# A change to a kernel

A Trainium2 kernel in Tile. Each change is traced through the code before it is run; then its result is given, and at the end why.

## The inputs

From the reference program:

~~~python
D_MODEL = 1024
BATCH = 1
SEQ = 512
DEPTH = 2
DEC_BATCH = 8
DEC_SEQ = 4
PAST_LEN = 1024
PAGE_SIZE = 128
N_A_LAYERS = DEPTH // 2
N_B_LAYERS = DEPTH - N_A_LAYERS
SSM_INNER = 2 * D_MODEL
SSM_HEAD_DIM = 64
SSM_HEADS = SSM_INNER // SSM_HEAD_DIM
SSM_GROUPS = 4
SSM_HEADS_PER_GROUP = SSM_HEADS // SSM_GROUPS
SSM_STATE = 128
CONV_WIDTH = 4
CONV_DIM = SSM_INNER + 2 * SSM_GROUPS * SSM_STATE
SSM_CHUNK = 128
SSM_IN_DIM = SSM_INNER + CONV_DIM + SSM_HEADS
ATT_HEAD_DIM = 128
KV_HEADS = D_MODEL // ATT_HEAD_DIM
WINDOWS = (128, 512, 2048)
DILATIONS = (1, 4, 16)
N_DIL_GROUPS = len(WINDOWS)
Q_HEADS = N_DIL_GROUPS * KV_HEADS
Q_WIDTH = Q_HEADS * ATT_HEAD_DIM
ATT_WIDTH = KV_HEADS * ATT_HEAD_DIM
B_IN_DIM = Q_WIDTH + ATT_WIDTH
WINDOW_MAX = max(WINDOWS)
N_BUCKETS = 32
MAX_DISTANCE = WINDOW_MAX
NORM_EPS = 1e-5
NEG_INF = -1e30
kernel_name = "yoco_ssd_dilated_window_step"
_drawn_inputs = setup_inputs
def setup_inputs(seed: int = 0) -> dict:
    key = jax.random.key(seed)
    ks = jax.random.split(key, 24)
    nrm = jax.random.normal
    f32 = jnp.float32
    n_old = min(WINDOW_MAX, PAST_LEN)
    dt0 = jnp.exp(jax.random.uniform(ks[0], (N_A_LAYERS, SSM_HEADS), f32)
                  * (math.log(0.1) - math.log(0.001)) + math.log(0.001))
    return {
        "x_prompt": nrm(ks[1], (BATCH, SEQ, D_MODEL), f32),
        "x_sample": nrm(ks[2], (DEC_BATCH, DEC_SEQ, D_MODEL), f32),
        "state_ssm": 0.5 * nrm(ks[3], (N_A_LAYERS, DEC_BATCH, SSM_HEADS, SSM_HEAD_DIM, SSM_STATE), f32),
        "state_conv": nrm(ks[4], (N_A_LAYERS, DEC_BATCH, CONV_WIDTH - 1, CONV_DIM), f32),
        "cache_kv": nrm(ks[5], (DEC_BATCH, n_old, 2, KV_HEADS, ATT_HEAD_DIM), f32),
        "a_norm": 1.0 + 0.02 * nrm(ks[6], (N_A_LAYERS, D_MODEL), f32),
        "a_w_in": nrm(ks[7], (N_A_LAYERS, D_MODEL, SSM_IN_DIM), f32) * D_MODEL ** -0.5,
        "a_conv_w": nrm(ks[8], (N_A_LAYERS, CONV_WIDTH, CONV_DIM), f32) * CONV_WIDTH ** -0.5,
        "a_conv_b": 0.02 * nrm(ks[9], (N_A_LAYERS, CONV_DIM), f32),
        "a_dt_bias": dt0 + jnp.log(-jnp.expm1(-dt0)),
        "a_A_log": jnp.log(jax.random.uniform(ks[10], (N_A_LAYERS, SSM_HEADS), f32, 1.0, 16.0)),
        "a_D": 1.0 + 0.02 * nrm(ks[11], (N_A_LAYERS, SSM_HEADS), f32),
        "a_gate_norm": 1.0 + 0.02 * nrm(ks[12], (N_A_LAYERS, SSM_INNER), f32),
        "a_w_out": nrm(ks[13], (N_A_LAYERS, SSM_INNER, D_MODEL), f32) * SSM_INNER ** -0.5,
        "rel_bias": 0.5 * nrm(ks[14], (N_BUCKETS, Q_HEADS), f32),
        "kv_norm": 1.0 + 0.02 * nrm(ks[15], (D_MODEL,), f32),
        "w_kv": nrm(ks[16], (D_MODEL, 2 * ATT_WIDTH), f32) * D_MODEL ** -0.5,
        "b_norm": 1.0 + 0.02 * nrm(ks[17], (N_B_LAYERS, D_MODEL), f32),
        "b_w_in": nrm(ks[18], (N_B_LAYERS, D_MODEL, B_IN_DIM), f32) * D_MODEL ** -0.5,
        "b_w_out": nrm(ks[19], (N_B_LAYERS, ATT_WIDTH, D_MODEL), f32) * ATT_WIDTH ** -0.5,
        "final_norm": 1.0 + 0.02 * nrm(ks[20], (D_MODEL,), f32),
    }
def setup_inputs(seed=0):
    import zlib
    import numpy as np
    out = dict(_drawn_inputs(seed))
    spreads = {}
    factors = {'a_D': 5.432, 'a_gate_norm': 4.046, 'kv_norm': 2.857, 'b_norm': 8.0, 'final_norm': 2.95}
    for name, (base, spread) in spreads.items():
        noise = np.random.default_rng([zlib.crc32(name.encode()), seed]).standard_normal(out[name].shape)
        drawn = base * np.exp(spread * noise) if base else spread * noise
        out[name] = __import__('jax').numpy.asarray(drawn.astype(out[name].dtype))
    for name, factor in factors.items():
        out[name] = (out[name] * factor).astype(out[name].dtype)
    return out
~~~

## The kernel

This version passes the check below. Parts that the changes do not touch are left out, as marked.

~~~python
import math
from contextlib import ExitStack
import numpy as np
import concourse.bacc as bacc
import concourse.bass as bass
import concourse.tile as tile
from concourse import mybir
from concourse._compat import with_exitstack
from concourse.masks import make_identity
F32 = mybir.dt.float32
F32R = mybir.dt.float32r
AF = mybir.ActivationFunctionType
ALU = mybir.AluOpType
AX = mybir.AxisListType
D = 1024
SEQ = 512
NB = 8
TS = 4
T = SEQ + NB * TS
HA = 256
HB = T - HA
KD = D // 128
NH = 32
HP = 64
NG = 4
NST = 128
INNER = 2048
CONV = 3072
NCT = CONV // 128
ATH = 8
PAST = 1024
NU = 640
SK = NU + TS
V0N = 32 * 63
V1N = 160
VN = V0N + 2 * V1N
EPS = 1e-5
NEG = -1e30
SLAB = 13
Z_AT = {1: range(2, 4), 2: range(4, 6), 3: range(6, 16)}
IN_ORDER = []
for _g in range(4):
    IN_ORDER += [("x", 16 + _g), ("x", 20 + _g)] + [("x", 4 * _g + _i) for _i in range(4)]
    if _g == 0:
        IN_ORDER[3:3] = [("z", 0), ("z", 1)]
    IN_ORDER += [("z", _i) for _i in Z_AT.get(_g, ())]
OCN = 1
POOL_A = (0, 1, 2, 3)
POOL_B = (0, 1, 2)
PRO, OFF, PACE = 9, 8, (57, 62, 64, 44)
LA, FA, FB = 2, 14, 15
def _bucket(dist):
    n = np.maximum(dist, 0)
    nf = np.maximum(n, 1).astype(np.float32)
    large = 16 + (np.log(nf / np.float32(16.0)) / np.float32(math.log(2048 / 16)) * np.float32(16.0)).astype(np.int32)
    return np.where(n < 16, n, np.minimum(large, 31))
def _one_hot(dist, valid):
    oh = np.zeros((33, dist.size), np.float32)
    d = np.where(valid, dist, 0).reshape(-1)
    v = valid.reshape(-1)
    col = np.arange(d.size)
    oh[_bucket(d)[v], col[v]] = 1.0
    oh[32, col[~v]] = 1.0
    return oh
def _union():
    low = np.arange(512)
    return np.concatenate([low[low % 16 < TS], np.arange(512, PAST)])
def _bias_one_hots():
# ... lines 69 to 81 left out
    for dil, nw in ((1, 128), (4, 128), (16, 128)):
        for t in range(TS):
            dd = PAST + t - pos
            smp.append(_one_hot(dd, (dd >= 0) & (dd % dil == 0) & (dd // dil <= nw)))
    return np.concatenate(parts, 1), np.stack(smp, 1)
def _consts():
# ... lines 88 to 112 left out
):
    nc = tc.nc
    dma = nc.sync.dma_start
    pinned = [False]
    def pin(ins):
        if pinned[0]:
            tc.keep_in_program_order(ins)
    hold = tc.keep_in_program_order
    def mm(*a, **k):
        pin(nc.tensor.matmul(*a, **k))
    def transpose(*a):
        pin(nc.tensor.transpose(*a))
    const = ctx.enter_context(tc.tile_pool(name="const", bufs=1))
    slab = ctx.enter_context(tc.tile_pool(name="slab", bufs=SLAB))
    wpool = ctx.enter_context(tc.tile_pool(name="wpool", bufs=2))
    psum = ctx.enter_context(tc.tile_pool(name="psum", bufs=1, space=bass.MemoryType.PSUM))
    dram = ctx.enter_context(tc.tile_pool(name="dram", bufs=1, space=bass.MemoryType.DRAM))
    def half(name, dt=F32, shape=(128, 4, T)):
        return slab.tile(list(shape), dt, name=name, tag="s")
    def pj(name, cols=512):
        return psum.tile([128, cols], F32, name=name, tag="pj", bufs=3)
    def pss(name, shape=(128, 512)):
        return psum.tile(list(shape), F32, name=name, tag="ss", bufs=5)
    def f32(ap):
        return ap.bitcast(F32)
    x_t = [half("x0"), half("x1")]
    gn = const.tile([128, 56], F32, name="gn")
# ... lines 140 to 142 left out
    ident = const.tile([128, 128], F32, name="ident")
    make_identity(nc, ident)
    ones = const.tile([128, 128], F32, name="ones")
    nc.vector.memset(ones, 1.0)
    inv = const.tile([128, 2], F32, name="inv")
    nc.vector.memset(inv[:, 0:1], 1.0 / D)
    nc.vector.memset(inv[:, 1:2], 0.25 / INNER)
    inv_d, inv_i = inv[:, 0:1], inv[:, 1:2]
    epst = const.tile([128, 1], F32, name="epst")
    nc.vector.memset(epst, EPS)
    warm = const.tile([128, 1], F32, name="warm")
    nc.scalar.activation(warm, epst, AF.Sqrt)
    csts = const.tile([128, 166], F32, name="csts")
    nc.gpsimd.dma_start(csts, cst)
    tri, smask, sel, hls = csts[:, 0:128], csts[:, 128:144], csts[:, 144:160], csts[:, 160:166]
    def fetch_w(src):
        raw = wpool.tile([128, 8, 128], F32, name="wraw", bufs=3)
        dma(raw, src)
        return raw
    def split_w(raw, both=None, lo_eng=nc.vector, fixed=False):
        if both is None:
            hi = wpool.tile([128, 8, 128], F32R, name="whi", bufs=2)
            lo = wpool.tile([128, 8, 128], F32R, name="wlo", bufs=2)
        else:
            hi, lo = both[:, 0], both[:, 1]
        a = nc.scalar.activation(hi, raw, AF.Copy)
        b = lo_eng.tensor_tensor(lo, raw, f32(hi), op=ALU.subtract)
        if fixed:
            hold(a)
            hold(b)
        return hi, lo
    def load_w(src, both=None, lo_eng=nc.vector):
        raw = fetch_w(src)
        with tc.high_priority():
            return split_w(raw, both, lo_eng)
    def hi_lo_rows(out, src, c, rows=128):
        nc.scalar.activation(out, src, AF.Copy, scale=hls[0:rows, c + 1:c + 2])
        nc.vector.scalar_tensor_tensor(out, src, hls[0:rows, c:c + 1], f32(out), op0=ALU.mult, op1=ALU.add)
    def thrice(dst, src):
        nc.gpsimd.tensor_copy(dst[:, :, 0:3 * TS].rearrange("p b (r c) -> p b r c", r=3),
                              src.rearrange("p (b c) -> p b c", c=TS)[:, :, None, :].to_broadcast([128, src.shape[1] // TS, 3, TS]))
    def proj_steps(p, ws, act_h, act_l, c0, c1, k0=0, k1=None):
        n = len(ws) * 8
        o = p[:, 0:c1 - c0]
        for k in range(k0, n if k1 is None else k1):
            hi, lo = ws[k // 8]
            ah, al = act_h[k // 4][:, k % 4, c0:c1], act_l[k // 4][:, k % 4, c0:c1]
            mm(o, hi[:, k % 8, :], ah, start=k == 0, stop=False)
            yield
            mm(o, hi[:, k % 8, :], al, start=False, stop=False)
            yield
            mm(o, lo[:, k % 8, :], ah, start=False, stop=k == n - 1)
            yield
    def full(*a, **k):
        for _ in proj_steps(*a, **k):
            pass
    BLK = (0, 128, 256, 384, T - 128)
    def ms_add(ms, sq, inv, first, last):
        for b, c0 in enumerate(BLK):
            mm(ms[:, b:b + 1], sq[:, c0:c0 + 128], inv, start=first and b == 0, stop=last, skip_group_check=True)
    def rstd_of(ms):
        sd = const.tile([128, 5], F32, name="sd", bufs=2)
# ... lines 205 to 215 left out
        rs = const.tile([128, T], F32, name="rstd", tag="rstd", bufs=2)
# ... lines 217 to 219 left out
    def rstd_fin(ms, n, b0s, dg, scale=1.0, later=False, keep=lambda ins: ins):
        nb = len(b0s)
        sd = const.tile([128, 5], F32, name="sd", bufs=2)
# ... lines 223 to 228 left out
        def spread():
            rp = pss("rp")
            mm(rp[:, 0:n], ones, dg[:, 0:n], start=True, stop=True)
            return rp
        return spread if later else spread()
    h1d = dram.tile([128, KD, T], F32, name="h1d")
    bvd = dram.tile([8, 32, VN], F32, name="bvd")
    bsd = dram.tile([8, 3, TS, SK], F32, name="bsd")
    acd = dram.tile([128, 128], F32, name="acd")
    ecd = dram.tile([128, 128], F32, name="ecd")
    asd = dram.tile([NH, 32], F32, name="asd")
    esd = dram.tile([NH, 32], F32, name="esd")
    eld = dram.tile([12, NH], F32, name="eld")
    vnd = dram.tile([NB, TS, ATH, 128], F32, name="vnd")
    def dap(t, off, ap):
        a = t[:]
        return bass.AP(tensor=a.tensor, offset=a.offset + off, ap=ap)
    actx = ExitStack()
    wk = actx.enter_context(tc.tile_pool(name="wk_a", bufs=2))
    ac = actx.enter_context(tc.tile_pool(name="ac", bufs=1))
    def tt(name, cols=T):
        return wk.tile([128, cols], F32, name=name, tag="t", bufs=4)
# ... lines 251 to 258 left out
    wd = wk.tile([128, 8, 32], F32, name="wd", bufs=1)
    dma(wd, w_dt)
    dcs = ac.tile([128, 2], F32, name="dcs")
# ... lines 262 to 265 left out
    cvp = ac.tile([128, NCT, 5], F32, name="cvp")
    dma(cvp, convp)
    scv = ac.tile([128, NCT, NB, 3], F32, name="scv")
    dma(scv, sconv)
    dsk = ac.tile([128, 16], F32, name="dsk")
    dma(dsk, dskip)
    cvo = ac.tile([128, NCT, 27], F32, name="cvo")
    sqx = [half("sqx0"), half("sqx1")]
    def x_square(i, c0, c1):
        hold(nc.scalar.activation(sqx[i][:, :, c0:c1], x_t[i][:, :, c0:c1], AF.Square))
    def x_sum(i, c0, c1):
        sq = sqx[i][:, :, c0:c1]
        hold(nc.vector.tensor_tensor(sq[:, 0:2], sq[:, 0:2], sq[:, 2:4], op=ALU.add))
        hold(nc.vector.tensor_tensor(sq[:, 0], sq[:, 0], sq[:, 1], op=ALU.add))
    def x_means(ms, i, c0, c1, one=False):
        n = c1 - c0
        b0s = [min(128 * b, n - 128) for b in range((n + 127) // 128)]
        for b, b0 in enumerate(b0s):
            mm(ms[:, b:b + 1], sqx[i][:, 0, c0 + b0:c0 + b0 + 128], inv_d, start=i + b == 0, stop=one or i == 1,
               skip_group_check=True)
        return ms, n, b0s
    def evac(o, p, rs):
        if rs is None:
            nc.scalar.copy(o, p)
        else:
            hold(nc.vector.tensor_tensor(o, p, rs, op=ALU.mult))
    def by_row(t, c0):
        return t[:, c0:c0 + NB * TS].rearrange("p (b c) -> p b c", c=TS)
    def conv_in(ti, pa, rs=None):
        cb = tt("cb", 3 + SEQ + NB * 7)
        cs = cb[:, 3 + SEQ:].rearrange("p (b c) -> p b c", c=7)
        nc.gpsimd.memset(cb[:, 0:3], 0.0)
        nc.gpsimd.tensor_copy(cs[:, :, 0:3], scv[:, ti])
        evac(cb[:, 3:3 + HA], pa[:, 0:HA], None if rs is None else rs[:, 0:HA])
        return cb, cs
    def conv_in2(cbs, pb, rs=None):
        cb, cs = cbs
        evac(cb[:, 3 + HA:3 + SEQ], pb[:, 0:SEQ - HA], None if rs is None else rs[:, HA:SEQ])
        evac(cs[:, :, 3:7], by_row(pb, SEQ - HA), None if rs is None else by_row(rs, SEQ))
    first = [16, 20, 0]
    def part(t, k, c0, c1):
        return t[k // 4][:, k % 4, c0:c1]
    def raw_high(k0, k1, c0, c1):
        for k in range(k0, k1):
            hold(nc.scalar.activation(part(x_h, k, c0, c1), part(x_t, k, c0, c1), AF.Copy, scale=g_a[:, k:k + 1]))
    def raw_low(k0, k1, c0, c1):
        for k in range(k0, k1):
            hold(nc.vector.scalar_tensor_tensor(part(x_l, k, c0, c1), part(x_t, k, c0, c1), g_a[:, k:k + 1],
                                                f32(part(x_h, k, c0, c1)), op0=ALU.mult, op1=ALU.subtract))
    def x_mul(k0, k1, c0, c1):
        for k in range(k0, k1):
            xk = part(x_t, k, c0, c1)
            hold(nc.vector.scalar_tensor_tensor(xk, xk, g_a[:, k:k + 1], rs_x[:, c0:c1], op0=ALU.mult, op1=ALU.mult))
    def x_high(c0, c1):
        for k in range(KD):
            hold(nc.scalar.activation(part(x_h, k, c0, c1), part(x_t, k, c0, c1), AF.Copy))
    def x_low(c0, c1, pool):
        for k in range(KD):
            hold((nc.gpsimd if k in pool else nc.vector).tensor_tensor(
                part(x_l, k, c0, c1), part(x_t, k, c0, c1), f32(part(x_h, k, c0, c1)), op=ALU.subtract))
    def passes(p, w, c0, c1, one=True, two=True, low_last=False):
        hi, lo = w
        o = p[:, 0:c1 - c0]
        second, third = ((lo, x_h), (hi, x_l)) if low_last else ((hi, x_l), (lo, x_h))
        for k in range(KD if one else 0):
            mm(o, hi[:, k, :], part(x_h, k, c0, c1), start=k == 0, stop=False)
            mm(o, second[0][:, k, :], part(second[1], k, c0, c1), start=False, stop=False)
        for k in range(KD if two else 0):
            mm(o, third[0][:, k, :], part(third[1], k, c0, c1), start=False, stop=k == KD - 1)
    def sums_of(c0, c1):
        ms = pss("ms")
        for i in range(2):
            sums = x_means(ms, i, c0, c1)
        return sums
    dga, dgb = tt("dgx"), tt("dgx")
    rs_x = const.tile([128, T], F32, name="rstd", tag="rstd", bufs=2)
# ... lines 342 to 392 left out
    tok = ac.tile([128, 6, 3, NH], F32, name="tok")
    dec = ac.tile([128, 12, NH], F32, name="dec")
    nega = ac.tile([128, 1], F32, name="nega")
    dp = [None]
    def dt_proj():
        dp[0] = pss("dp")
        for k in range(KD):
            for j in range(4):
                xk = x_t[k // 4][:, k % 4, :]
                o = dp[0][32 * j:32 * j + 32]
                mm(o[:, 0:128], wd[:, k, :], xk[:, 128 * j:128 * j + 128], start=k == 0, stop=False, skip_group_check=True)
                mm(o[:, 128:136], wd[:, k, :], xk[:, SEQ + 8 * j:SEQ + 8 * j + 8], start=False, stop=k == KD - 1,
                   skip_group_check=True)
    def dt_chain():
# ... lines 407 to 437 left out
        dma(dec, dap(eld, 0, [[0, 128], [1, 12 * NH]]))
        nc.gpsimd.memset(pads, 0.0)
        for i, s in enumerate((t2, t0, t4)):
            for r in range(2):
# ... lines 442 to 456 left out
    def conv(ti, pa, pb, out):
        cbs = conv_in(ti, pa)
        conv_in2(cbs, pb)
        conv_out(ti, cbs, out)
    def conv_out(ti, cbs, out):
        cb, cs = cbs
        nc.gpsimd.tensor_copy(cvo[:, ti, 0:3], cb[:, SEQ:SEQ + 3])
        nc.gpsimd.tensor_copy(cvo[:, ti, 3:27].rearrange("p (b c) -> p b c", c=3), cs[:, :, 4:7])
        n = SEQ + NB * 7
        o = tt("co", n)
# ... lines 467 to 474 left out
    def samp(a):
        v = a[:, SEQ + 3:SEQ + 4]
        return bass.AP(tensor=v.tensor, offset=v.offset, ap=[v.ap[0], [7, NB], [1, TS]])
    def bc(ap, n):
        return ap[:, :, None].to_broadcast([ap.shape[0], ap.shape[1], n])
    BT, CT = half("BT"), half("CT")
# ... lines 481 to 483 left out
    ssq = ac.tile([128, T], F32, name="ssq")
    def conv_dst(ti):
        if ti >= 16:
            return (BT if ti < 20 else CT)[:, ti % 4, :]
        if ti % 4 == 0:
            xs_t[ti // 4] = half("xs")
        return xs_t[ti // 4][:, ti % 4, :]
    def conv_tile(ti, w):
        pa, pb = pj("pa"), pj("pb")
        yield from proj_steps(pa, [w], x_h, x_l, 0, HA)
        yield from proj_steps(pb, [w], x_h, x_l, HA, T)
        conv(ti, pa[:, 0:HA], pb[:, 0:HB], conv_dst(ti))
    def z_part(g, i, th, p, c0, c1):
        p = p[:, 0:c1 - c0]
        nc.scalar.activation(th[:, c0:c1], p, AF.Tanh, scale=0.5)
        nc.vector.scalar_tensor_tensor(uz_t[g][:, i, c0:c1], th[:, c0:c1], 1.0, p, op0=ALU.add, op1=ALU.mult)
    def z_tile(zi, w):
        g, i = zi // 4, zi % 4
        if i == 0:
            uz_t[g] = half("uz")
        th = tt("zth")
        for c0, c1 in ((0, HA), (HA, T)):
            p = pj("pa" if c0 == 0 else "pb")
            yield from proj_steps(p, [w], x_h, x_l, c0, c1)
            z_part(g, i, th, p, c0, c1)
        z_done[g] = i + 1
        if g in v_done:
            gate_mul_a(g, i)
    def gate_skip(g):
        v, xs = v_t[g], xs_t[g]
        for i in range(4):
            vi = v[:, i, :]
            nc.vector.scalar_tensor_tensor(vi, xs[:, i, :], dsk[:, 4 * g + i:4 * g + i + 1], vi, op0=ALU.mult, op1=ALU.add)
        v_done.add(g)
        for i in range(z_done.get(g, 0)):
            gate_mul_a(g, i)
    def gate_mul_a(g, i):
        vi, uz = v_t[g][:, i, :], uz_t[g][:, i, :]
        last = g == 3
        (nc.vector if last else nc.gpsimd).tensor_tensor(vi, vi, uz, op=ALU.mult)
        if g == 0 and i == 0:
            nc.scalar.activation(ssq, vi, AF.Square)
            return
        sq = tt("sq")
        nc.scalar.activation(sq, vi, AF.Square)
        if last and i == 3:
            sq_last.append(sq)
        else:
            nc.gpsimd.tensor_tensor(ssq, ssq, sq, op=ALU.add)
    sq_last = []
    grp = {}
    def ssm_chunk(g, c):
        if c == 0:
            v_t[g] = half("v")
            grp[g] = {"st": None}
        xs, v, G = xs_t[g], v_t[g], grp[g]
        hs = slice(8 * g, 8 * g + 8)
        cc = slice(c * 128, (c + 1) * 128)
        m_t = wk.tile([128, 8, 128], F32, name="m", bufs=2)
        dma(m_t, dap(acd, (32 * c + 8 * g) * 128, [[0, 128], [128, 8], [1, 128]]))
        for h in range(8):
            nc.scalar.activation(m_t[:, h, :], m_t[:, h, :], AF.Relu, scale=-1.0,
                                 bias=tok[:, c, 0, 8 * g + h:8 * g + h + 1])
        nc.scalar.activation(m_t, m_t, AF.Exp, scale=-1.0)
        cbp = pss("cbp")
        transpose(cbp[:, 128:256], BT[:, g, cc], ident)
        mm(cbp[:, 0:128], BT[:, g, cc], CT[:, g, cc], start=True, stop=True)
        xp = pss("xp", (128, 4, 128))
        for i in range(4):
            transpose(xp[:, i, :], xs[:, i, cc], ident)
        bt = wk.tile([128, 128], F32, name="btok")
        nc.scalar.copy(bt, cbp[:, 128:256])
        xph = xp.rearrange("p a (h d) -> p (a h) d", d=HP)
        xdt = wk.tile([128, 8, HP], F32, name="xdt", tag="xd", bufs=3)
        nc.vector.tensor_tensor(xdt, xph, bc(tok[:, c, 1, hs], HP), op=ALU.mult)
        xdd = wk.tile([128, 8, HP], F32, name="xdd", tag="xd", bufs=3)
        nc.vector.tensor_tensor(xdd, xph, bc(tok[:, c, 2, hs], HP), op=ALU.mult)
        cbm = wk.tile([128, 128], F32, name="cbm")
        nc.vector.tensor_tensor(cbm, cbp[:, 0:128], tri, op=ALU.mult)
        nc.vector.tensor_tensor(m_t, m_t, cbm[:, None, :].to_broadcast([128, 8, 128]), op=ALU.mult)
        ea = None
        if c:
            ea = wk.tile([128, 4, 128], F32, name="ea", bufs=1)
            for s in range(2):
                dma(ea[64 * s:64 * s + 64], dap(ecd, (32 * c + 8 * g + s) * 128, [[0, 64], [256, 4], [1, 128]]))
        yield
        csp = pss("csp", (128, 8, HP))
        mm(csp.rearrange("p a b -> p (a b)"), bt, xdd.rearrange("p a b -> p (a b)"), start=True, stop=True)
        st = G["st"]
        sn = wk.tile([128, 8, HP], F32, name="st")
        if c:
            nc.gpsimd.tensor_tensor(sn, st, bc(dec[:, c, hs], HP), op=ALU.mult)
            nc.vector.tensor_tensor(sn, csp, sn, op=ALU.add)
            yo = pss("yo", (128, 4, 128))
            for i in range(4):
                mm(yo[:, i, :], st[:, 2 * i:2 * i + 2, :].rearrange("p a b -> p (a b)"), CT[:, g, cc],
                   start=True, stop=True)
            nc.vector.tensor_tensor(ea, yo, ea, op=ALU.mult)
        else:
            nc.scalar.copy(sn, csp)
        G["st"] = sn
        yd = pss("yd", (128, 4, 128))
        for i in range(4):
            for s in range(2):
                mm(yd[64 * s:64 * s + 64, i, :], xdt[:, 2 * i + s, :], m_t[:, 2 * i + s, :], start=True, stop=True)
        if c == 0:
            nc.scalar.copy(v[:, :, cc], yd)
        else:
            nc.vector.tensor_tensor(v[:, :, cc], yd, ea, op=ALU.add)
        if c == 3:
            nc.scalar.dma_start(ssmP[:, 512 * g:512 * g + 512], sn.rearrange("p a b -> p (a b)"))
    def ssm_quad(g, q):
        xs, v, G = xs_t[g], v_t[g], grp[g]
        hs = slice(8 * g, 8 * g + 8)
        if q == 0:
            bp = wk.tile([128, 2, 4, 32], F32, name="bp", bufs=1)
            cp = wk.tile([128, 2, 4, 32], F32, name="cp", bufs=1)
            nc.gpsimd.memset(bp, 0.0)
            thrice(bp.rearrange("p q j c -> p (q j) c"), BT[:, g, SEQ:T])
            nc.gpsimd.memset(cp, 0.0)
            nc.gpsimd.tensor_copy(cp.rearrange("p q j c -> p (q j) c")[:, :, 0:TS],
                                  CT[:, g, SEQ:T].rearrange("p (b c) -> p b c", c=TS))
            as_ = wk.tile([128, 8, 32], F32, name="as", bufs=1)
            dma(as_, dap(asd, 8 * g * 32, [[0, 128], [32, 8], [1, 32]]))
            es = wk.tile([128, 4, 32], F32, name="es", bufs=1)
# ... lines 609 to 614 left out
        for jp in range(2):
            s_t.append(wk.tile([128, 2, 512], F32, name="s0", bufs=2))
            dma(s_t[jp], s0[g, :, 4 * q + 2 * jp:4 * q + 2 * jp + 2, :])
        xpd = wk.tile([128, 4, 4, 32], F32, name="xpd", bufs=1)
        nc.gpsimd.memset(xpd, 0.0)
        for i in range(4):
            thrice(xpd[:, i], xs[:, i, SEQ + 16 * q:SEQ + 16 * q + 16])
# ... lines 622 to 631 left out
        bt = wk.tile([128, 128], F32R, name="btr", bufs=1)
        hi_lo_rows(bt, cbp[:, 128:256], 0)
        cbm = wk.tile([128, 16], F32, name="cbs")
        with tc.high_priority():
            nc.vector.tensor_tensor(cbm, cbp[:, 0:16], smask, op=ALU.mult)
        yos = wk.tile([128, 512], F32, name="yos", bufs=1)
        nc.scalar.copy(yos, yo)
        xph = xp.rearrange("p a (h d) -> p (a h) d", d=HP)
        xdt = wk.tile([128, 8, HP], F32, name="xdt", tag="xd", bufs=3)
        with tc.high_priority():
            nc.vector.tensor_tensor(xdt, xph, bc(tok[:, 4 + q, 1, hs], HP), op=ALU.mult)
        xdd = wk.tile([128, 8, HP], F32, name="xdd", tag="xd", bufs=3)
        with tc.high_priority():
            nc.vector.tensor_tensor(xdd, xph, bc(tok[:, 4 + q, 2, hs], HP), op=ALU.mult)
        xr = wk.tile([128, 8, HP], F32R, name="xr", bufs=1)
        hi_lo_rows(xr, xdd, 2)
        ms = wk.tile([128, 8, 16], F32, name="ms")
        nc.vector.tensor_tensor(ms, as_[:, :, sq_], bc(tok[:, 4 + q, 0, hs], 16), op=ALU.subtract)
        nc.vector.tensor_scalar(ms, ms, 0.0, None, op0=ALU.min)
# ... lines 651 to 664 left out
        tmp = wk.tile([128, 4, 4, TS], F32, name="ytmp")
# ... lines 666 to 669 left out
        def update(j):
            up = pss("up", (128, 8, HP))
            mm(up.rearrange("p a b -> p (a b)"), bt[32 * j:32 * j + 32, :],
               xr[32 * j:32 * j + 32].rearrange("p a b -> p (a b)"), start=True, stop=True)
            sv = s_t[j // 2][:, j % 2, :].rearrange("p (a b) -> p a b", b=HP)
            nc.vector.tensor_tensor(sv, up, sv, op=ALU.add)
            if j % 2:
                nc.scalar.dma_start(ssmS[g, :, 4 * q + j - 1:4 * q + j + 1, :], s_t[j // 2])
# ... lines 678 to 681 left out
    def v_split(g, i):
        gg = g_gate[:, 4 * g + i:4 * g + i + 1]
        if i == 0:
            v_h[g], v_l[g] = half("vh", F32R), half("vl", F32R)
        nc.scalar.activation(v_h[g][:, i, :], v_t[g][:, i, :], AF.Copy, scale=gg)
        nc.vector.scalar_tensor_tensor(v_l[g][:, i, :], v_t[g][:, i, :], gg, f32(v_h[g][:, i, :]),
                                       op0=ALU.mult, op1=ALU.subtract)
    v_h, v_l = [None] * 4, [None] * 4
    def filler_a():
        nxt = load_w(w_in[5])
        for i, (kind, t) in enumerate(IN_ORDER):
            if i < 5:
                continue
            w = nxt
            if i + 1 < len(IN_ORDER):
                nxt = load_w(w_in[i + 1])
            yield from (conv_tile if kind == "x" else z_tile)(t, w)
            if kind == "x" and t == 3:
                yield from tok_transposes()
            if kind == "z" and t in (13, 14):
                for j in range(4):
                    v_split(t - 13, j)
    def run(n):
        for _ in range(n):
            if next(fill, 0) == 0:
                return
    units = [(f, (g, i)) for g in range(4) for f, i in
             ((ssm_chunk, 0), (ssm_chunk, 1), (ssm_quad, 0), (ssm_chunk, 2), (ssm_chunk, 3), (ssm_quad, 1))]
    conv_in2(cbs[2], pb2, rs_x)
# ... lines 711 to 728 left out
    live = []
    for u in range(len(units) + 1):
        pace = PACE[min(u, len(units) - 1) // 6]
        if u < len(units):
            live.append(units[u][0](*units[u][1]))
            next(live[u])
        run(pace // 2)
        if u:
            next(live[u - 1], 0)
            run(pace - pace // 2)
            next(live[u - 1], 0)
            if u == len(units):
                run(10000)
            if u % 6 == 0:
# ... lines 743 to 747 left out
    for g in (2, 3):
        for i in range(4):
            v_split(g, i)
    ms = pss("ms")
    actx.close()
    bctx = ExitStack()
    wk = bctx.enter_context(tc.tile_pool(name="wk_b", bufs=2))
    h1 = [wk.tile([128, 4, T], F32, name=f"h1_{i}", bufs=1) for i in range(2)]
    def perm(ap, n):
        return ap.rearrange("p (n i r) -> p n r i", n=n, r=4)
    def blk(ap, n):
        return ap.rearrange("p (n r i) -> p n r i", n=n, r=4)
    h_h = [half("hh0", F32R), half("hh1", F32R)]
    h_l = [half("hl0", F32R), half("hl1", F32R)]
    hss = wk.tile([128, T], F32, name="hss", bufs=1)
    sqs = [None]
    def h1_tile(m, pa, pb):
        xk = wk.tile([128, T], F32, name="xk", bufs=2)
        dma(xk, xT[:, m, :])
        hm = h1[m // 4][:, m % 4, :]
        nc.vector.tensor_tensor(blk(hm[:, 0:HA], 2), perm(pa[:, 0:HA], 2), perm(rs_v[:, 0:HA], 2), op=ALU.mult)
        nc.vector.tensor_tensor(blk(hm[:, HA:SEQ], 2), perm(pb[:, 0:SEQ - HA], 2), perm(rs_v[:, HA:SEQ], 2), op=ALU.mult)
        nc.vector.tensor_tensor(hm[:, SEQ:T], pb[:, SEQ - HA:HB], rs_v[:, SEQ:T], op=ALU.mult)
        nc.vector.tensor_tensor(blk(hm[:, 0:SEQ], 4), blk(hm[:, 0:SEQ], 4), perm(xk[:, 0:SEQ], 4), op=ALU.add)
        nc.vector.tensor_tensor(hm[:, SEQ:T], hm[:, SEQ:T], xk[:, SEQ:T], op=ALU.add)
        hh, hl = h_h[m // 4][:, m % 4, :], h_l[m // 4][:, m % 4, :]
        nc.scalar.activation(hh, hm, AF.Copy, scale=g_kv[:, m:m + 1])
        nc.vector.scalar_tensor_tensor(hl, hm, g_kv[:, m:m + 1], f32(hh), op0=ALU.mult, op1=ALU.subtract)
        if m == 0:
            nc.scalar.activation(hss, hm, AF.Square)
            return
        sq = wk.tile([128, T], F32, name="sqb", bufs=2)
        nc.scalar.activation(sq, hm, AF.Square)
        if m < KD - 1:
            nc.gpsimd.tensor_tensor(hss, hss, sq, op=ALU.add)
        sqs[0] = sq
    def load_out(m):
        return [load_w(w_out[m, :, 0:8, :]), load_w(w_out[m, :, 8:16, :])]
    def bias_tables():
        rl = wk.tile([66, 96], F32, name="rl", tag="tv", bufs=1)
        relt = wk.tile([66, 96], F32R, name="relt", bufs=1)
        for i in range(2):
            dma(rl[33 * i:33 * i + 33, :], rel.rearrange("p a b -> p (a b)"))
        hi_lo_rows(relt, rl, 4, 66)
        relt = relt.rearrange("p (a b) -> p a b", a=3)
        def hot(t_, src):
            for i in range(2):
                nc.gpsimd.dma_start(t_[33 * i:33 * i + 33], src)
        def fetch(q):
            oh = wk.tile([66, 2 * SK], F32R, name="oh", tag="tb", bufs=2)
            if q < 2:
                oh = oh[:, 0:VN // 2]
                hot(oh, ohp[:, q * (VN // 2):(q + 1) * (VN // 2)])
            elif q < 8:
                oh = oh.rearrange("p (a b) -> p a b", a=2)
                hot(oh, ohs[:, 2 * q - 4:2 * q - 2, :])
            return oh
        nxt = fetch(0)
        yield
        for q in range(8):
            oh, nxt = nxt, fetch(q + 1)
            if q < 2:
                ov = wk.tile([32, VN // 2], F32, name="ov", tag="tv", bufs=1)
                c = 0
                while c < VN // 2:
                    a = q * (VN // 2) + c
                    g, end = (0, V0N) if a < V0N else (1, V0N + V1N) if a < V0N + V1N else (2, VN)
                    n = min(504, end - a, VN // 2 - c)
                    bp_ = pss("bvp")
                    mm(bp_[0:32, 0:n], relt[:, g, :], oh[:, c:c + n], start=True, stop=True)
                    nc.vector.tensor_copy(ov[:, c:c + n], bp_[0:32, 0:n])
                    c += n
                    yield
                dma(bvd[:, :, q * (VN // 2):(q + 1) * (VN // 2)], ov[0:8, None, :].to_broadcast([8, 32, VN // 2]))
                continue
            bsr = wk.tile([32, 2, SK], F32, name="bsr", tag="tv", bufs=1)
            g, t = divmod(2 * q - 4, TS)
            for i in range(2):
                b0, b1 = pss("bs0"), pss("bs1")
                mm(b0[0:32, 0:512], relt[:, g, :], oh[:, i, 0:512], start=True, stop=True)
                mm(b1[0:32, 0:SK - 512], relt[:, g, :], oh[:, i, 512:SK], start=True, stop=True)
                nc.vector.tensor_copy(bsr[:, i, 0:512], b0[0:32])
                nc.scalar.copy(bsr[:, i, 512:SK], b1[0:32, 0:SK - 512])
                yield
            dma(bsd[:, g, t:t + 2, :], bsr[0:8])
    tables = bias_tables()
    nxt = load_out(0)
    prev = None
    for m in range(KD):
        w = nxt
        pa, pb = pj("pa"), pj("pb")
        if m == 0:
            full(pa, w, v_h, v_l, 0, HA, 0, 12)
            full(pb, w, v_h, v_l, HA, T, 0, 12)
            full(pa, w, v_h, v_l, 0, HA, 12, 15)
            full(pb, w, v_h, v_l, HA, T, 12, 15)
            ms_add(ms, ssq, inv_i, True, False)
            ms_add(ms, sq_last[0], inv_i, False, True)
            full(pa, w, v_h, v_l, 0, HA, 15)
            full(pb, w, v_h, v_l, HA, T, 15)
            nxt = load_out(1)
            prev = pa, pb
            continue
        if m == 1:
            full(pa, w, v_h, v_l, 0, HA, 0, 5)
            rs_v = rstd_of(ms)
            h1_tile(0, *prev)
            full(pa, w, v_h, v_l, 0, HA, 5)
        else:
            full(pa, w, v_h, v_l, 0, HA)
        if m + 1 < KD:
            nxt = load_out(m + 1)
        full(pb, w, v_h, v_l, HA, T)
        h1_tile(m, pa, pb)
        next(tables, 0)
    KT = [half("kt0"), half("kt1")]
    Vb = [half("vb0", shape=(128, 4, 4, 128)), half("vb1", shape=(128, 4, 4, 128))]
    Vr = [half("vr0", shape=(128, 4, 4, 128)), half("vr1", shape=(128, 4, 4, 128))]
    vsn = wk.tile([32, ATH, 128], F32, name="vsn", bufs=1)
    def v_out(h, pa, pb):
        vt = wk.tile([128, T], F32, name="vt", bufs=3)
# ... lines 869 to 882 left out
    def regroup():
        for i, r, n in moves[0:3]:
            nc.gpsimd.dma_start(Vr[i][32 * n:32 * n + 32, r], Vb[i][32 * r:32 * r + 32, n])
        del moves[0:3]
    def k_out(h, pa, pb):
        kt = KT[h // 4][:, h % 4, :]
        nc.vector.tensor_tensor(kt[:, 0:HA], pa[:, 0:HA], rs_h[:, 0:HA], op=ALU.mult)
        nc.vector.tensor_tensor(kt[:, HA:T], pb[:, 0:HB], rs_h[:, HA:T], op=ALU.mult)
        dma(kvT[:, h, :], kt)
        yield
    order = [(v_out, h, 8 + h) for h in range(ATH)] + [(k_out, h, h) for h in range(ATH)]
    nxt = load_w(wkv[8])
    prev = iter(())
    for i, (f, h, wi) in enumerate(order):
        w = [nxt]
        pa, pb = pj("pa"), pj("pb")
        if i == 0:
            full(pa, w, h_h, h_l, 0, HA, 0, 7)
            nxt = load_w(wkv[order[1][2]])
            full(pb, w, h_h, h_l, HA, T, 0, 7)
            full(pa, w, h_h, h_l, 0, HA, 7)
            ms = pss("ms")
            ms_add(ms, hss, inv_d, True, False)
            ms_add(ms, sqs[0], inv_d, False, True)
            full(pb, w, h_h, h_l, HA, T, 7)
            prev = pa, pb
            continue
        if i == 1:
            full(pa, w, h_h, h_l, 0, HA, 0, 5)
            rs_h = rstd_of(ms)
            prev = v_out(0, *prev)
            next(prev)
            full(pa, w, h_h, h_l, 0, HA, 5)
        else:
            full(pa, w, h_h, h_l, 0, HA, 0, 5)
            next(prev, 0)
            full(pa, w, h_h, h_l, 0, HA, 5)
        if i + 1 < len(order):
            nxt = load_w(wkv[order[i + 1][2]])
        full(pb, w, h_h, h_l, HA, T, 0, 4)
# ... lines 923 to 935 left out
    b_h, b_l = [half("bh0", F32R)], [half("bl0", F32R)]
    b_h.append(half("bh1", F32R))
    b_l.append(half("bl1", F32R))
    for k in range(KD):
        tmp = wk.tile([128, T], F32, name="hb", bufs=4)
# ... lines 941 to 949 left out
    wk = bctx.enter_context(tc.tile_pool(name="wk_d", bufs=2))
    y_t = [half("y0"), half("y1")]
    o_s = half("os", shape=(128, 2, ATH, 128))
    lse = wk.tile([128, 16], F32, name="lse", bufs=1)
    lsm = wk.tile([128, 16], F32, name="lsm", bufs=1)
    u_s = wk.tile([128, ATH, NB * TS], F32, name="us", bufs=1)
    y_s = wk.tile([128, ATH, NB * TS], F32, name="ys", bufs=1)
    qpad = [wk.tile([128, NB, 32], F32, name=f"qpad{i}", bufs=1) for i in range(2)]
    sbt = wk.tile([128, SK], F32, name="sbt", bufs=1)
    for t_ in qpad + [sbt]:
        nc.gpsimd.memset(t_, 0.0)
    scale = 1.0 / math.sqrt(128.0)
    qp_t = {}
    y_h, y_l = [None, None], [None, None]
    def q_proj(h, g, w):
        if g == 0:
            qp_t[h] = wk.tile([128, 3, SEQ], F32, name="qp", bufs=2)
        qp, qs = qp_t[h], qpad[h % 2]
        pa, pb = pj("pa"), pj("pb")
        yield from proj_steps(pa, [w], b_h, b_l, 0, HA)
        nc.scalar.activation(qp[:, g, 0:HA], pa[:, 0:HA], AF.Copy, scale=scale)
        yield from proj_steps(pb, [w], b_h, b_l, HA, T)
        nc.scalar.activation(qp[:, g, HA:SEQ], pb[:, 0:SEQ - HA], AF.Copy, scale=scale)
        nc.scalar.activation(qs[:, :, TS * g:TS * g + TS], pb[:, SEQ - HA:HB].rearrange("p (b t) -> p b t", t=TS),
                             AF.Copy, scale=scale)
    def gate_proj(h, w):
        u = y_t[1][:, 3, 0:SEQ] if h == 7 else wk.tile([128, SEQ], F32, name="u", bufs=1)
        for c0, c1 in ((HA, T), (0, HA)):
            p = pj("pa" if c0 == 0 else "pb")
            yield from proj_steps(p, [w], b_h, b_l, c0, c1)
            for o, q in ((u[:, c0:min(c1, SEQ)], p[:, 0:HA]), (u_s[:, h, :], p[:, SEQ - HA:HB]))[0:1 if c0 == 0 else 2]:
                nc.scalar.activation(o, q, AF.Tanh, scale=0.5)
                nc.vector.scalar_tensor_tensor(o, o, 1.0, q, op0=ALU.add, op1=ALU.mult)
            if h == 6:
                assert h in att_done
                gates[h] = u
                gate_mul(h, c0, min(c1, SEQ))
                if c0:
                    sample_y()
# ... lines 989 to 991 left out
    def gate_mul(h, c0=0, c1=SEQ):
        if h not in gates or h not in att_done:
            return
        yt = y_t[h // 4][:, h % 4, c0:c1]
        nc.vector.scalar_tensor_tensor(yt, yt, 0.5, gates[h][:, c0:c1], op0=ALU.mult, op1=ALU.mult)
        if h in (3, 4):
            y_h[h // 4], y_l[h // 4] = half("yh", F32R), half("yl", F32R)
        for hh in range(0 if h == 3 else h, h + 1 if h > 2 else 0):
            y_split(hh, c0, c1)
    gates, att_done = {}, set()
    def split2(dh, dl, src):
        nc.scalar.activation(dh, src, AF.Copy)
        nc.vector.tensor_tensor(dl, src, f32(dh), op=ALU.subtract)
    def y_split(h, c0, c1):
        i, k = h // 4, h % 4
        split2(y_h[i][:, k, c0:c1], y_l[i][:, k, c0:c1], y_t[i][:, k, c0:c1])
    def bias_tile(h):
        bt = wk.tile([128, 512], F32, name="bt", bufs=2)
        for r in range(4):
            dma(bt[32 * r:32 * r + 32, 0:256].rearrange("p (a c) -> p a c", c=32),
                dap(bvd, h * 32 * VN + r * 8 * 63 + 31, [[VN - 1, 32], [63, 8], [1, 32]]))
            dma(bt[32 * r:32 * r + 32, 256:512].rearrange("p (a c) -> p a c", a=2),
                dap(bvd, h * 32 * VN + V0N + 31, [[VN - 1, 32], [V1N, 2], [1, 128]]))
        return bt
    def attend(h, n):
# ... lines 1017 to 1031 left out
        s_ = wk.tile([128, 512], F32, name="s", bufs=3)
        mx = wk.tile([128, 4], F32, name="mx", bufs=4)
# ... lines 1034 to 1049 left out
        pt = wk.tile([128, 3, 128], F32, name="pt", bufs=2)
# ... lines 1051 to 1060 left out
        on = wk.tile([128, 128], F32, name="on", bufs=1)
# ... lines 1062 to 1077 left out
    def sample_bias(h):
        for j in range(4):
            dma(sbt[32 * j:32 * j + 12, :], dap(bsd, h * 12 * SK, [[SK, 12], [1, SK]]))
    def sample(h, q):
# ... lines 1082 to 1085 left out
        vn = wk.tile([TS, 4, 128], F32, name="vn", bufs=1)
        dma(vn, dap(vnd, h * 128 + 4 * q * TS * ATH * 128, [[ATH * 128, TS], [TS * ATH * 128, 4], [1, 128]]))
        s1, s2 = pss("s1"), pss("s2")
        for jp in range(2):
            kc = wk.tile([128, 2, NU], F32, name="kc", bufs=2)
# ... lines 1091 to 1098 left out
        ss = wk.tile([128, SK], F32, name="ss", bufs=1)
        mx = wk.tile([128, 4], F32, name="mxs", bufs=2)
# ... lines 1101 to 1106 left out
        nc.scalar.activation(ss, ss, AF.Exp, bias=mx[:, 2:3], accum_out=lsm[:, i16:i16 + 1])
        nc.gpsimd.tensor_copy(lse[:, i16:i16 + 1], mx[:, 2:3])
        nc.vector.reciprocal(mx[:, 3:4], lsm[:, i16:i16 + 1])
        vc = []
        for jp in range(2):
            vc.append(wk.tile([128, 2, 5, 128], F32, name="vc", bufs=2))
# ... lines 1113 to 1118 left out
        wt = wk.tile([128, 6, 128], F32, name="wt", bufs=1)
# ... lines 1120 to 1124 left out
        for i in range(6):
            for j in range(4):
                rows = slice(32 * j, 32 * j + 32)
                if i < 5:
                    mm(so[rows, :], wt[:, i, rows], vc[j // 2][:, j % 2, i, :], start=i == 0, stop=False, skip_group_check=True)
                else:
                    mm(so[rows, :], wt[0:TS, 5, rows], vn[:, j, :], start=False, stop=True, skip_group_check=True)
        nc.scalar.activation(o_s[:, q, h, :], so, AF.Copy, scale=mx[:, 3:4])
    def combine():
# ... lines 1134 to 1144 left out
        def all_groups(a):
            return a[:, None, :, :].to_broadcast([16, 3, 4, TS])
# ... lines 1147 to 1158 left out
        cmw = sbt[:, 0:272].rearrange("p (a b) -> p a b", b=16)
        ws, cm = cmw[:, 16, :], cmw[:, 0:16, :]
        nc.vector.tensor_copy(ws, lp2[:, 0:16])
        nc.vector.tensor_tensor(cm, sel[:, None, :].to_broadcast([128, 16, 16]), bc(ws, 16), op=ALU.mult)
        yield
        oc = pss("oc", (128, ATH, 2, 16))
        for h in range(ATH):
            for q in range(2):
                mm(oc[:, h, q, :], o_s[:, q, h, :], cm[:, 2 * h + q, :], start=True, stop=True)
                if OCN and q % 2:
                    run(OCN)
        nc.scalar.copy(y_s, oc.rearrange("p h q c -> p h (q c)"))
        sample_y()
    def sample_y():
        if len(late_smp) == 1:
            nc.vector.scalar_tensor_tensor(y_s, y_s, 0.5, u_s, op0=ALU.mult, op1=ALU.mult)
            for i in range(2):
                split2(y_h[i][:, :, SEQ:T], y_l[i][:, :, SEQ:T], y_s[:, 4 * i:4 * i + 4, :])
        late_smp.append(1)
    op_t, op_n, bt_t, late_att, late_smp = {}, {}, {}, [], []
    tiles = []
    for h in range(1, ATH):
        tiles += [(q_proj, (h, g), 3 * h + g) for g in range(3)]
        if h in (2, 4):
            tiles.append((gate_proj, (h // 2 - 1,), 23 + h // 2))
    tiles += [(gate_proj, (h,), 24 + h) for h in (2, 3, 4, 7, 5, 6)]
    def filler():
        nxt = load_w(wb[tiles[0][2]])
        for i, (f, a, _) in enumerate(tiles):
            w = nxt
            if i + 1 < len(tiles):
                nxt = load_w(wb[tiles[i + 1][2]])
            yield from f(*a, w)
        yield from out_proj()
    def out_proj():
# ... lines 1194 to 1200 left out
        def get(m):
            if m < KD and m not in wos:
                wos[m] = load_w(wo[m], None if m < 2 else half("wo", F32R, (128, 2, 8, 128)), nc.gpsimd)
        def norm_sum(part, c0, c1):
            n = c1 - c0
            b0s = (0, 128, n - 128) if n > 256 else (0, 128)
            ms = pss("ms")
            for s_ in (0, 1):
                for b, b0 in enumerate(b0s):
                    mm(ms[:, b:b + 1], (accs, tmps)[s_][part if s_ == 0 else 1][:, b0:b0 + 128], inv_d,
                       start=s_ == 0 and b == 0, stop=s_ == 1, skip_group_check=True)
            return ms, n, b0s
        def norm_mul(sums, part, c0, c1):
            ms, n, b0s = sums
            rs = rstd_fin(ms, n, b0s, dgs[part])
            for m in range(0, KD, 2):
                hm = h2[m // 4][:, m % 4:m % 4 + 2, c0:c1]
                nc.vector.tensor_tensor(hm, hm, rs[:, None, 0:n].to_broadcast([128, 2, n]), op=ALU.mult)
                dma(yT[:, m:m + 2, c0:c1], hm)
        get(0)
        parts = ((HA, T), (0, HA))
        for part, (c0, c1) in enumerate(parts):
            n = c1 - c0
            acc = accs[part]
            for m in range(KD):
                get(m + 1)
                p = pj("pa")
                yield from proj_steps(p, [wos[m]], y_h, y_l, c0, c1)
                if part and m == 0:
                    sums = norm_sum(0, *parts[0])
                if part and m == 1:
                    norm_mul(sums, 0, *parts[0])
                hm = h2[m // 4][:, m % 4, c0:c1]
                sq = acc if m == 0 else tmps[m % 2]
                nc.vector.tensor_tensor(hm, p[:, 0:n], hm, op=ALU.add)
                nc.scalar.activation(sq[:, 0:n], hm, AF.Square)
                if 0 < m < KD - 1:
                    nc.gpsimd.tensor_tensor(acc[:, 0:n], acc[:, 0:n], sq[:, 0:n], op=ALU.add)
                nc.scalar.activation(hm, hm, AF.Copy, scale=g_f[:, m:m + 1])
        norm_mul(norm_sum(1, *parts[1]), 1, *parts[1])
    def run(n):
        for _ in range(n):
            if next(fill, 0) == 0:
                return
    units = [(f, (h, i)) for h in range(ATH - 1) for f, i in
             ((attend, 0), (sample, 0), (attend, 1), (attend, 2), (sample, 1), (attend, 3))]
    units += [(attend, (7, 2)), (sample, (7, 0)), (sample, (7, 1)), (attend, (7, 3)), (combine, ()), (attend, (7, 0)), (attend, (7, 1))]
    for g in range(3):
        for _ in q_proj(0, g, load_w(wb[g])):
            pass
    fill = filler()
    live = []
    for u in range(len(units) + LA + 1):
        i = u - LA
        if i >= 1:
            next(live[i - 1], 0)
        if 0 <= i < len(units):
            next(live[i], 0)
            run(FA)
            next(live[i], 0)
        if u < len(units):
            f, a = units[u]
            if f is attend and a[0] not in bt_t:
                bt_t[a[0]] = bias_tile(a[0])
            live.append(f(*a))
            next(live[u])
        run(FB)
    run(10000)
    bctx.close()
_IN = ("xT", "w_in", "w_dt", "w_out", "wkv", "wb", "wo", "gains", "convp", "dconst", "dskip", "sconv", "s0", "ck", "cv",
       "rel", "ohp", "ohs", "cst", "seg")
_OUT = {
    "yT": (128, KD, T),
    "kvT": (128, 16, T),
    "convT": (128, NCT, 27),
# ... lines 1276 to 1278 left out
def _pack(i):
    i = {k: np.asarray(v) for k, v in i.items()}
    def wtiles(w, k):
        n = w.shape[1] // 128
        return w.reshape(k, 128, n, 128).transpose(2, 1, 0, 3)
    def cols(v):
        return v.reshape(-1, 128).T
    x = np.concatenate([i["x_prompt"].reshape(SEQ, D), i["x_sample"].reshape(NB * TS, D)], 0)
    wa = i["a_w_in"][0]
    order = [t + 16 if k == "x" else t for k, t in IN_ORDER]
    wb = wtiles(i["b_w_in"][0], KD)
    border = [8 * g + h for h in range(ATH) for g in range(3)] + list(range(24, 32))
    cache = i["cache_kv"][:, _union()]
    ck = cache[:, :, 0].reshape(2, 4, NU, ATH, 128).transpose(3, 0, 4, 1, 2)
    cv = cache[:, :, 1].reshape(2, 4, 5, 128, ATH, 128).transpose(4, 0, 3, 1, 2, 5)
    rel = np.concatenate([i["rel_bias"], np.full((1, 24), NEG, np.float32)], 0).reshape(33, 3, 8)
    rel = np.concatenate([rel, np.zeros((33, 3, 24), np.float32)], 2)
    ohp, ohs = _bias_one_hots()
    cst, seg = _consts()
    out = {
        "xT": x.T.reshape(KD, 128, T).transpose(1, 0, 2),
        "w_in": wtiles(wa[:, :5120], KD)[order],
        "w_dt": wa[:, 5120:].reshape(KD, 128, NH).transpose(1, 0, 2),
        "w_out": wtiles(i["a_w_out"][0], 16),
        "wkv": wtiles(i["w_kv"], KD),
        "wb": wb[border],
        "wo": wtiles(i["b_w_out"][0], KD),
        "gains": np.concatenate([cols(i["a_norm"][0]), cols(i["a_gate_norm"][0]), cols(i["kv_norm"]),
                                 cols(i["b_norm"][0]), cols(i["final_norm"]), np.zeros((128, 8), np.float32)], 1),
        "convp": np.concatenate([i["a_conv_w"][0], i["a_conv_b"]], 0).reshape(5, NCT, 128).transpose(2, 1, 0),
        "dconst": np.tile(np.stack([i["a_dt_bias"][0], i["a_A_log"][0]], 1), (4, 1)),
# ... lines 1310 to 1321 left out
def _unpack(r):
# ... lines 1323 to 1325 left out
    yp[inv] = yt[:SEQ]
    kv = r["kvT"].transpose(2, 1, 0).reshape(T, 2, ATH, 128)
    kvp = np.empty((SEQ, 2, ATH, 128), np.float32)
    kvp[inv] = kv[:SEQ]
    cv = r["convT"].transpose(2, 1, 0).reshape(27, CONV)
    sp = r["ssmP"].reshape(NST, NH, HP).transpose(1, 2, 0)
    ss = r["ssmS"].reshape(NG, NST, NB, 8, HP).transpose(2, 0, 3, 4, 1)
    return (
# ... lines 1334 to 1338 left out
        np.ascontiguousarray(cv[3:]).reshape(1, NB, 3, CONV),
        kvp.reshape(1, SEQ, 2, ATH, 128),
        np.ascontiguousarray(kv[SEQ:]).reshape(NB, TS, 2, ATH, 128),
    )
def kernel(**inputs):
    from concourse.bass_utils import run_bass_kernel_spmd
    arrays = _pack(inputs)
    nc = bacc.Bacc("TRN2", target_bir_lowering=False, num_devices=1)
    ins = [nc.dram_tensor(k, arrays[k].shape, mybir.dt.from_np(arrays[k].dtype), kind="ExternalInput").ap() for k in _IN]
    outs = [nc.dram_tensor(k, s, F32, kind="ExternalOutput").ap() for k, s in _OUT.items()]
    with tile.TileContext(nc) as tc:
        tile_yoco_step(tc, *ins, *outs)
    r = run_bass_kernel_spmd(nc, [arrays], core_ids=[0])
    return _unpack(r.results[0])
~~~

## The check

Each version is built for the chip and then run in the instruction-level simulator with its race detector on. The run must end, and the outputs must be finite and agree with the reference within bounds. A version can fail by a data race, a semaphore race, a deadlock, NaN or inf, wrong values, a read of memory that it has not written, or a refusal by the build. The simulator fills memory that was never written with NaN and refuses most reads of bytes that still belong to an earlier tile. Tile gives a tile its slot at its first write; tiles of one tag take their slots in the order in which the code first writes them, while other ready work may be reordered; a deadlock over slots is found when the kernel is built.

## Change 1, to the kernel above

~~~diff
--- before.py
+++ after.py
@@ -44,7 +44,7 @@
     if _g == 0:
         IN_ORDER[3:3] = [("z", 0), ("z", 1)]
     IN_ORDER += [("z", _i) for _i in Z_AT.get(_g, ())]
-OCN = 1
+OCN, SKIP = 2, 1
 POOL_A = (0, 1, 2, 3)
 POOL_B = (0, 1, 2)
 PRO, OFF, PACE = 9, 8, (57, 62, 64, 44)
@@ -526,11 +526,7 @@
             return
         sq = tt("sq")
         nc.scalar.activation(sq, vi, AF.Square)
-        if last and i == 3:
-            sq_last.append(sq)
-        else:
-            nc.gpsimd.tensor_tensor(ssq, ssq, sq, op=ALU.add)
-    sq_last = []
+        nc.gpsimd.tensor_tensor(ssq, ssq, sq, op=ALU.add)
     grp = {}
     def ssm_chunk(g, c):
         if c == 0:
@@ -760,7 +756,6 @@
     h_h = [half("hh0", F32R), half("hh1", F32R)]
     h_l = [half("hl0", F32R), half("hl1", F32R)]
     hss = wk.tile([128, T], F32, name="hss", bufs=1)
-    sqs = [None]
     def h1_tile(m, pa, pb):
         xk = wk.tile([128, T], F32, name="xk", bufs=2)
         dma(xk, xT[:, m, :])
@@ -778,9 +773,7 @@
             return
         sq = wk.tile([128, T], F32, name="sqb", bufs=2)
         nc.scalar.activation(sq, hm, AF.Square)
-        if m < KD - 1:
-            nc.gpsimd.tensor_tensor(hss, hss, sq, op=ALU.add)
-        sqs[0] = sq
+        (nc.gpsimd if m < KD - 1 else nc.vector).tensor_tensor(hss, hss, sq, op=ALU.add)
     def load_out(m):
         return [load_w(w_out[m, :, 0:8, :]), load_w(w_out[m, :, 8:16, :])]
     def bias_tables():
@@ -841,8 +834,7 @@
             full(pb, w, v_h, v_l, HA, T, 0, 12)
             full(pa, w, v_h, v_l, 0, HA, 12, 15)
             full(pb, w, v_h, v_l, HA, T, 12, 15)
-            ms_add(ms, ssq, inv_i, True, False)
-            ms_add(ms, sq_last[0], inv_i, False, True)
+            ms_add(ms, ssq, inv_i, True, True)
             full(pa, w, v_h, v_l, 0, HA, 15)
             full(pb, w, v_h, v_l, HA, T, 15)
             nxt = load_out(1)
@@ -902,8 +894,7 @@
             full(pb, w, h_h, h_l, HA, T, 0, 7)
             full(pa, w, h_h, h_l, 0, HA, 7)
             ms = pss("ms")
-            ms_add(ms, hss, inv_d, True, False)
-            ms_add(ms, sqs[0], inv_d, False, True)
+            ms_add(ms, hss, inv_d, True, True)
             full(pb, w, h_h, h_l, HA, T, 7)
             prev = pa, pb
             continue
@@ -1165,7 +1156,7 @@
         for h in range(ATH):
             for q in range(2):
                 mm(oc[:, h, q, :], o_s[:, q, h, :], cm[:, 2 * h + q, :], start=True, stop=True)
-                if OCN and q % 2:
+                if q:
                     run(OCN)
         nc.scalar.copy(y_s, oc.rearrange("p h q c -> p h (q c)"))
         sample_y()
@@ -1238,8 +1229,11 @@
                     nc.gpsimd.tensor_tensor(acc[:, 0:n], acc[:, 0:n], sq[:, 0:n], op=ALU.add)
                 nc.scalar.activation(hm, hm, AF.Copy, scale=g_f[:, m:m + 1])
         norm_mul(norm_sum(1, *parts[1]), 1, *parts[1])
+    ahead = [0]
     def run(n):
-        for _ in range(n):
+        m = min(n, ahead[0]) if n > OCN else 0
+        ahead[0] -= m
+        for _ in range(n - m):
             if next(fill, 0) == 0:
                 return
     units = [(f, (h, i)) for h in range(ATH - 1) for f, i in
@@ -1252,6 +1246,8 @@
     live = []
     for u in range(len(units) + LA + 1):
         i = u - LA
+        if u == len(units) - 3 + SKIP:
+            ahead[0] = ATH * OCN
         if i >= 1:
             next(live[i - 1], 0)
         if 0 <= i < len(units):
~~~

### Trace

1. The diff in order.
 - `OCN, SKIP = 2, 1`: a module integer goes from 1 to 2, and a new integer appears.
 - `gate_mul_a`: the special case for g=3, i=3 goes. Every `sq` (tag "t", 4 slots) is now added into `ssq` on GpSimd, and `sq_last` goes.
 - `sqs` goes. `h1_tile` adds the m=7 `sq` into `hss` on VectorE instead of handing it to PE.
 - m==0 of the output loop: one `ms_add(ms, ssq, inv_i, True, True)` instead of two calls.
 - i==0 of the KV loop: one `ms_add(ms, hss, inv_d, True, True)`.
 - `combine`: `if q: run(OCN)`.
 - The second `run` gains `ahead`, a budget of filler steps to withhold.
 - The unit loop sets `ahead[0] = ATH * OCN` at one value of u.

2. `ssq`. Its first write is `nc.scalar.activation(ssq, vi, AF.Square)` at g=0, i=0. The fifteen others come through `tensor_tensor(ssq, ssq, sq, op=ALU.add)` on GpSimd, the last now included.
 - Operands are SBUF F32 [128, 544] starting at partition 0, which is legal for GpSimd.
 - Is the last addend still counted? It was a separate PE term and is now inside `ssq`, so the sum holds 16 squares either way.
 - Does any printed line still read `sq_last` or `sqs`? The printed readers were the two removed `ms_add` calls. Some phase lines are left out and cannot be checked for those names.

3. Can the single `ms_add` lose columns? `start=first and b == 0, stop=last` gives start=True for column 0 only and stop=True for all five; `skip_group_check=True` is set.
 - b=0 (columns 0:128 of `sq` as stationary, M=128, N=1) clears the bits of the whole bank on all four quadrants and writes column 0.
 - b=1 to 4 (starts 128, 256, 384, 416) write columns 1 to 4 without start. The Trainium skill's PSUM page states that such a matmul overwrites where the bit is clear and adds where it is set. Their bits were cleared by b=0 and each column is written once, so each overwrites.
 - The former second call supplied the add. None is needed now that the addend sits in `ssq` or `hss`. Values agree up to float rounding.

4. `ssq` is read after `actx.close()`. Could a `wk_b` tile take its bytes early? The reading line `ms_add(ms, ssq, ...)` stands at the same place in the m==0 branch as before, and a release depends on all accessors. What vanishes is a second late reader, `sq_last[0]`, so one "t" slot is released after the GpSimd add rather than after PE. The wait on PE that goes with it guarded that slot; the GpSimd read replaces it as accessor.
 - A cycle over GpSimd, where the last `ssq` add stands behind an `oh` DMA waiting for `ssq`'s bytes? `fetch` is first run by `next(tables, 0)` at m=2 (m=0 and the printed m=1 branch order: m=1 reaches `next(tables, 0)` too, since only m=0 continues). Correction: first at m=1. In either case the bytes can only be handed over after `ssq`'s accessors, the add among them, have been scheduled, so the add precedes that DMA in GpSimd's queue.

5. `hss`. m=0 writes it on ScalarE, m=1..6 add on GpSimd, m=7 adds on VectorE. The m=7 add reads `hss` after the m=6 GpSimd write: a cross-engine dependency through one tile, which gets its semaphore from access tracking. Both inputs start at partition 0, the same quadrant.
 - PE side: `full(pa, w, h_h, h_l, 0, HA, 7)` precedes the sum and already needs `h_h` of m=7 from the same `h1_tile(7)` call. The add waits on ScalarE's square and GpSimd's m=6 add, neither of which needs the KV loop's `ms`. No cycle.
 - `sqb` has 2 slots and its m=7 reader is now VectorE, so it is freed earlier than by PE.

6. `run` and `ahead`. `run` is rebound before `fill = filler()`, and `combine` looks the name up when it executes. `run(OCN)` has n=2, and 2 > 2 is false, so nothing is withheld there. 14, 15 and 10000 are above 2. `combine` is driven from `units`, not from `fill`, so `fill` is not re-entered.
 - Units: 7·6 + 7 = 49. Indices 42..48 are attend(7,2), sample(7,0), sample(7,1), attend(7,3), combine, attend(7,0), attend(7,1). The trigger is u = 49−3+1 = 47, reached once, with `ahead` = 16.

7. Filler position by hand. A projection yields 24 steps per half, 48 per tile; 29 tiles give 1392 (hidden lines of `gate_proj` could add to that). gate 7 ends at 1296, gate 5 at 1344, gate 6 covers 1344..1392, with its first half done at 1368.
 - u=0 and 1 run 15 each, u≥2 run 29 each: 1335 after u=46, in both versions. First trips are unchanged since `ahead` is 0.
 - u=47, before: 1364. After: `run(14)` withholds 14 and runs 0, then `run(15)` withholds 2 and runs 13: 1348.
 - u=48: the `oc` loop runs 8 steps before, 16 after. End of u=48: 1401 before, 1393 after.
 - `run(10000)` finds `ahead` at 0, so it exhausts the filler.

8. Which `sample_y` does the work? It acts only when `len(late_smp) == 1`, so on the second of its two calls. If `oc` follows the first `next` at u=48: the loop goes 1348 to 1364, `combine` calls first, and gate 6 calls at 1368 inside the following `run(14)` and does the work. Formerly gate 6 came first.
 - Is everything written in the new order? `y_s` was written by `nc.scalar.copy(y_s, oc...)` before. `u_s[:, 6]` is written in the inner loop just above the `if h == 6` call; heads 7 and 5 end by 1344. `y_h`/`y_l` were allocated at gates 3 and 4.
 - If a hidden yield puts `oc` after `run(14)`: 1362 to 1378, gate 6 calls at 1368 and `combine` does the work, as before.
 - Either way the split is done by 1378 in program order, and `out_proj`, whose first half reads `SEQ:T`, starts after 1392.

9. `assert h in att_done` for head 6: attend(6,3) is index 41, past its last `next` by u=44; the withheld steps only make gate 6 later. gate 7, which uses `y_t[1][:, 3]`, ended before u=47, so its order against attend(7, ·) does not move. `out_proj`'s second half (from 1584) falls in `run(10000)`, after all units.

10. PSUM during `oc`: it holds one "ss" slot; the extra filler steps use "pj" tiles, which occupy other banks (3 + 5 slots = 8 banks). Gate 6's evacuation allocates no "ss" tile and no slab half, so the order of first writes in those tags is untouched. Gate 6's `u` (1 slot) follows gate 5's `gate_mul` at 1344.

11. Weighing. Both norm sums keep every term, the single-shot `ms_add` rests on overwrite where b=0 cleared the bits, and the filler shift of 8 to 16 steps keeps all printed producers before consumers. The riskiest new access is gate 6's `sample_y` reading `y_s`, closed by the copy that stands ahead of `combine`'s own `sample_y` call. The remaining doubt is hidden yields and hidden uses of the removed names. The forecast is a pass.

Verdict before the run: it passes the check (chance of passing: 91 in 100).

### Result

The version passed the check.

## Why change 1 passed

A near version read memory that it had not written, or went out of bounds:

~~~text
RuntimeError: Attempt to read data for sbuf tensor yh_10669 (id: 975) accessed memory that's potentially conflicting with
  - kt0_5734 (line 131, id: 548)
~~~

From that version to this one:

~~~diff
--- before.py
+++ after.py
@@ -45,5 +45,5 @@
         IN_ORDER[3:3] = [("z", 0), ("z", 1)]
     IN_ORDER += [("z", _i) for _i in Z_AT.get(_g, ())]
-OCN = 4
+OCN, SKIP = 2, 1
 POOL_A = (0, 1, 2, 3)
 POOL_B = (0, 1, 2)
@@ -1159,5 +1159,4 @@
                 if q:
                     run(OCN)
-                    ahead[0] += OCN
         nc.scalar.copy(y_s, oc.rearrange("p h q c -> p h (q c)"))
         sample_y()
@@ -1248,4 +1247,6 @@
     for u in range(len(units) + LA + 1):
         i = u - LA
+        if u == len(units) - 3 + SKIP:
+            ahead[0] = ATH * OCN
         if i >= 1:
             next(live[i - 1], 0)
~~~

The easiest place to break is the filler count around `combine`'s `oc` loop. Gate 6's projection ends after step 1392. The next step is `out_proj`'s first matmul, which reads `SEQ:T` of `y_h`. Those columns are written only by the second `sample_y` call.

`ahead[0] = ATH * OCN` at u=47 withholds 16 steps before the loop spends 8·2 = 16. The loop therefore covers 1348 to 1364, or 1362 to 1378 if it follows `run(14)`. Both calls then precede step 1393.

The near version had `OCN = 4` and added to `ahead` only inside the loop, so it repaid after spending. Its 32 steps ran 1364 to 1396, or 1378 to 1410, and crossed 1392 before `combine`'s call. Gate 6's call, being the first, had only appended to `late_smp`. `out_proj` then read `yh` columns not yet written, likely bytes last held by `kt0`, as the message names. The rule that bytes must be written before they are read is the checker's; the counts come from the code, and `combine`'s hidden yields leave the loop's exact start open.

On a chip. No chip run of this version is shown, and a pass in the simulator leaves that open.

The trace in hindsight. The forecast was right. Step 8 decided it, with step 7's counts: 29 tiles of 48 give 1392, 1335 after u=46, 1348 after u=47, and the split done by 1378. These recount correctly. Step 11 called gate 6's read of `y_s` the riskiest access; the near run shows the tighter one is `out_proj`'s read of `yh`, which step 8 had closed in its last line. Steps 7 and 8 rested on left-out lines of `gate_proj` and `combine`, and step 2 on unseen readers of the removed names. The pass settles these for this build: no hidden reader broke it, and the split came before the read. The exact place of the loop within u=48 stays open.

To carry over. When a change alters how many filler steps a generator is driven inside another unit, recount the cumulative steps at that unit against the step where the filler first reads what the unit has yet to write; steps repaid afterwards do not protect that read.
